# A change to a kernel

A Trainium2 kernel in raw Bass. Each change is traced through the code before it is run; then its result is given, and at the end why.

## The inputs

From the reference program:

~~~python
D_MODEL = 1024
BATCH = 1
SEQ = 512
DEPTH = 2
GRID_W = 64
CTX_LEN = 256
HEAD_DIM = 64
N_MIXERS = 4
N_HEADS = D_MODEL // HEAD_DIM
GROUP_HEADS = N_HEADS // N_MIXERS
GROUP_W = GROUP_HEADS * HEAD_DIM
D_MIX = N_MIXERS * GROUP_W
CHUNK = 64
DN_CONV = 3
NA_KH = 8
NA_KW = 16
DF_HEAD_DIM = HEAD_DIM // 2
Q_BLOCK = 128
ROPE_BASE = 10000.0
D_FF = 2816
FFN_CONV = 3
EPS = 1e-6
DN_W = 4 * GROUP_W + 4 * GROUP_HEADS
NA_W = 3 * GROUP_W
DF_W = 3 * GROUP_W
HG_W = 5 * GROUP_W
P_IN = DN_W + NA_W + DF_W + HG_W
kernel_name = "hybrid_parallel_group_diffusion_block"
_drawn_inputs = setup_inputs
def setup_inputs(seed: int = 0) -> dict:
    key = jax.random.key(seed)
    ks = jax.random.split(key, 24)
    f32 = jnp.float32
    nrm = lambda k, shape, s: jax.random.normal(k, shape, f32) * s
    gain = lambda k, shape: 1.0 + 0.02 * jax.random.normal(k, shape, f32)
    dt = jnp.exp(jax.random.uniform(ks[10], (DEPTH, 2, GROUP_HEADS), f32, math.log(1e-3), math.log(1e-1)))
    return {
        "x": nrm(ks[0], (BATCH, SEQ, D_MODEL), 1.0),
        "c": nrm(ks[1], (BATCH, D_MODEL), 1.0),
        "ctx": nrm(ks[2], (BATCH, CTX_LEN, D_MODEL), 1.0),
        "c_ctx": nrm(ks[3], (D_MODEL,), 1.0),
        "w_ada": nrm(ks[4], (DEPTH, D_MODEL, 6 * D_MODEL), 0.5 * D_MODEL ** -0.5),
        "b_ada": nrm(ks[5], (DEPTH, 6 * D_MODEL), 0.02),
        "norm1_w": gain(ks[6], (DEPTH, D_MODEL)),
        "norm2_w": gain(ks[7], (DEPTH, D_MODEL)),
        "w_in": nrm(ks[8], (DEPTH, D_MODEL, P_IN), D_MODEL ** -0.5),
        "dn_conv_w": nrm(ks[9], (DEPTH, DN_CONV, 3 * GROUP_W), DN_CONV ** -0.5),
        "dn_a_log": jnp.log(jax.random.uniform(ks[11], (DEPTH, 2, GROUP_HEADS), f32, 1.0, 16.0)),
        "dn_dt_bias": dt + jnp.log(-jnp.expm1(-dt)),
        "dn_norm_w": gain(ks[12], (DEPTH, HEAD_DIM)),
        "na_rpb": nrm(ks[13], (DEPTH, GROUP_HEADS, 2 * NA_KH - 1, 2 * NA_KW - 1), 0.02),
        "df_lambda": nrm(ks[14], (DEPTH, 4, DF_HEAD_DIM), 0.1),
        "df_norm_w": gain(ks[15], (DEPTH, 2 * DF_HEAD_DIM)),
        "hg_lb_raw": nrm(ks[16], (DEPTH, 2, GROUP_W), 0.1),
        "hg_norm_w": gain(ks[17], (DEPTH, HEAD_DIM)),
        "w_out": nrm(ks[18], (DEPTH, D_MIX, D_MODEL), D_MIX ** -0.5),
        "w_up": nrm(ks[19], (DEPTH, D_MODEL, 2 * D_FF), D_MODEL ** -0.5),
        "ffn_conv_w": nrm(ks[20], (DEPTH, FFN_CONV, D_FF), FFN_CONV ** -0.5),
        "w_down": nrm(ks[21], (DEPTH, D_FF, D_MODEL), D_FF ** -0.5),
        "final_norm_w": gain(ks[22], (D_MODEL,)),
    }
def setup_inputs(seed=0):
    import zlib
    import numpy as np
    out = dict(_drawn_inputs(seed))
    spreads = {}
    factors = {'norm1_w': 6.572,
     'norm2_w': 6.422,
     'dn_norm_w': 8.0,
     'na_rpb': 64.0,
     'df_lambda': 3.155,
     'df_norm_w': 64.0,
     'hg_lb_raw': 7.949,
     'hg_norm_w': 8.0,
     'final_norm_w': 8.055}
    for name, (base, spread) in spreads.items():
        noise = np.random.default_rng([zlib.crc32(name.encode()), seed]).standard_normal(out[name].shape)
        drawn = base * np.exp(spread * noise) if base else spread * noise
        out[name] = __import__('jax').numpy.asarray(drawn.astype(out[name].dtype))
    for name, factor in factors.items():
        out[name] = (out[name] * factor).astype(out[name].dtype)
    return out
~~~

## The kernel

This version passes the check below. Parts that the changes do not touch are left out, as marked.

~~~python
import math
from contextlib import ExitStack
from itertools import chain
import numpy as np
import concourse.bass as bass
from concourse import mybir
P = 128
DM = 1024
KT = DM // P
LAT, CTX = 512, 256
T = LAT + CTX
TT = T // P
CT = CTX // P
SEG = ((0, CTX), (CTX, T))
DEPTH = 2
GW = 256
HD = 64
NH = 4
CH = 64
DFF = 2816
FT = DFF // P
P_IN = 3856
EPS = 1e-6
LEVELS = 6
NEG = -1e30
GRID = 64
C_ID, C_MEAN, C_BLK, C_ROT = 0, 128, 256, 384
C_NEG = 512
C_INC = 768
C_AJ = 1024
C_NAM = 1278
C_CHK = 1342
C_EPS, C_ONE = 1344, 1345
C_COS, C_SIN, C_SCAN = 1346, 1858, 2370
NC_ = C_SCAN + T
W_N1, W_N2, W_BADA, W_DNC, W_FFC = 0, 8, 16, 64, 82
W_ALOG, W_DTB, W_DNN, W_DFN, W_HGN = 148, 156, 164, 228, 292
W_LAM, W_LB, W_RPB, W_BA = 356, 484, 492, 548
NW = W_BA + KT * 16
COL = dict(dnq=0, dnk=256, dnv=512, dng=768, naq=1040, nak=1296, nav=1552, dfq=1808, dfk=2064,
           dfv=2320, hgq=2576, hgv=2832, hgf=3088, hgb=3344, hgg=3600)
COL_BA = 1024
# ... lines 43 to 113 left out
    lb = np.asarray(a["hg_lb_raw"]).reshape(DEPTH, 2, 2, P).transpose(3, 0, 1, 2).reshape(P, 8)
# ... lines 115 to 124 left out
INPUTS = ["x", "c", "ada", "win", "wout", "wup", "wdn", "small", "fin", "const", "masks"]
# ... lines 126 to 128 left out
    def unit(into=None, **u):
        units.append(u)
        if into is None:
            steps.append(("unit", u))
        else:
            fills[into].append(u)
    def group(l, g):
        names = [["dnq", "dnk", "dnv", "dng"], ["hgf", "hgb", "hgq", "hgv", "hgg"],
                 ["naq", "nak", "nav"], ["dfq", "dfk", "dfv"]][g]
        return l, g, names
    def emit_group(l, g, names, into=None):
        base = (g % 2) * ZG
        fm, tm = 0, 0
# ... lines 142 to 153 left out
        last = l == DEPTH - 1
# ... lines 155 to 199 left out
EARLY = 6
MIXERS = ("dn", "hg", "na", "df")
OTHERS, LASTS = (0, 1, 2, 3, 6, 7), (4, 5)
FMPOS = dict(dnq=0, dnk=1 * 2, dnv=2 * 2, hgq=0, hgf=2, hgb=4, naq=0, nak=2, dfq=0, dfk=2)
ZG = 6 * T + 2 * TT * GW
PARTS = ((0, 12), (12, 22))
SLOT = KT * GW
SLOTS = 3
# ... lines 208 to 232 left out
DN_PE = ["tr", "R", "kb", "kk", "kq", "N"] + [f"{x}{i}" for i in range(5) for x in "XY"] + \
        [f"{x}{j}" for j in range(2) for x in "KVO"]
DN_ACT = ["init", "kbT", "exp"] + [f"X{i}" for i in range(5)] + ["V0", "V1"]
DN_DVE = ["kb", "R", "NT", "at", "M"] + [f"L{i}" for i in range(5)] + ["R0", "S0", "R1", "S1", "O"]
HG_WT = ["E"] + [f"M{i}" for i in range(1, LEVELS + 1)]
HG_LV = [f"L{i}" for i in range(LEVELS + 1)]
HG_P = [f"P{i}" for i in range(LEVELS + 1)]
HG_C = ["C0", "C1"]
HG_U = ["U0", "U1", "O"]
# ... lines 242 to 255 left out
def planned(units, points):
    plan = [[] for _ in range(points)]
    n = sum(len(u["banks"]) for u in units)
    assert n <= points, (n, points)
    at = 0
    for u in units:
        if u["kind"] == "ada":
            plan[min(at * points // n, points - 1)].append((u, [None]))
        for b in u["banks"]:
            plan[at * points // n].append((u, [b]))
            at += 1
    return plan
class Turns:
    def __init__(self, chain):
        self.chain, self.counts, self.last = chain, {}, None
    def __call__(self, sem=None):
        sem = self.chain if sem is None else sem
        self.counts[sem.name] = self.counts.get(sem.name, 0) + 1
        self.last = (sem, self.counts[sem.name])
        return sem, 1
PR_PE = [f"n{i}" for i in range(4)] + ["cum"]
PR_ACT = [f"{x}{i}" for i in range(6) for x in "ms"] + [f"{x}{i}" for i in range(4) for x in "qr"] + ["b1", "b2", "b3"]
PR_DVE = [f"c{i}" for i in range(6)] + [f"l{i}" for i in range(4)] + ["b1", "b2", "b3", "b4"]
HP_ACT = ["lb1", "lb2"] + [f"{x}{i}" for i in range(4) for x in "ek"]
HP_DVE = ["lb1", "lb2"] + [f"{x}{i}" for i in range(4) for x in "clb"]
DP_PE = [f"r{i}" for i in range(4)]
DP_DVE = ["d"] + [f"r{i}" for i in range(4)] + ["lam"]
def at(order, n, name):
    return n * len(order) + order.index(name) + 1
def at2(order, n, name, d):
    return 2 * (n * len(order) + order.index(name)) + d + 1
def hybrid_backbone(nc, A, out):
    fp32, bf16, u8 = mybir.dt.float32, mybir.dt.bfloat16, mybir.dt.uint8
    ALU = mybir.AluOpType
    ACT = mybir.ActivationFunctionType
    AX = mybir.AxisListType
    MUL, ADD, SUB, MAX, MIN = ALU.mult, ALU.add, ALU.subtract, ALU.max, ALU.min
# ... lines 293 to 296 left out
    with ctx:
        def sb(name, cols, dt=fp32):
            return ctx.enter_context(nc.sbuf_tensor(name, [P, cols], dt))
        def sem(name):
            return ctx.enter_context(nc.semaphore(name))
        X = sb("residual", KT * T)
        H = sb("normed", KT * T)
        Y = sb("mixed", KT * T)
        Z = sb("projected", 2 * ZG)
        RING = sb("ring", SLOTS * SLOT)
        SC = sb("silu_c", 2 * DM)
        JUNK = sb("junk", DM, bf16)
        CST = sb("constants", NC_)
        MSK = sb("level_masks", 2 * (LEVELS + 1) * P, u8)
        SM = sb("small", DEPTH * NW)
        FIN = sb("final_w", KT)
        MOD = sb("modulation", DEPTH * 2 * 48)
        AB = sb("norm_gain", 5 * 2 * KT)
        LBV = sb("lower_bounds", 16)
        ST = sb("stats", 192)
        SCR = sb("scratch", 5120)
        PS = ctx.enter_context(nc.psum_tensor("psum", [P, 8 * 512], fp32))
        def bank(b, a=0, e=512):
            return PS[:, 512 * b + a:512 * b + e]
        def seg3(t, n, w=T):
            return t.rearrange("p (n w) -> p n w", n=n, w=w)
        Xv, Hv, Yv = seg3(X[:, :], KT), seg3(H[:, :], KT), seg3(Y[:, :], KT)
        IDN = CST[:, C_ID:C_ID + P]
        cc = lambda c, n=1: CST[:, c:c + n]
        sm = lambda l, c, n=1: SM[:, l * NW + c:l * NW + c + n]
# ... lines 327 to 346 left out
        prep_pe, prep_act, prep_dve = sem("prep_pe"), sem("prep_act"), sem("prep_dve")
# ... lines 348 to 352 left out
        hp_act, hp_dve = sem("hg_prep_act"), sem("hg_prep_dve")
# ... lines 354 to 358 left out
        pe_chain, act_chain, dve_chain = sem("pe_chain"), sem("act_chain"), sem("dve_chain")
        N_LOADS = 7
# ... lines 361 to 369 left out
        def slot(u, n=SLOT):
            o = (u["r"] % SLOTS) * SLOT
            return RING[:, o:o + n]
        def weights(u):
            return arrived[u["r"] % SLOTS], 16 * (u["r"] // SLOTS + 1)
# ... lines 375 to 400 left out
        ORD = ([0, 1, 2, 3, 4, 5], [1, 0, 5, 4, 3, 2])
        YS = 2 * T
        def dn_buf(d, name, n):
            off = dict(kb=0, rhs=0, kbT=256, vn=256, vb=512, kdec=768, D=1024, X=1024, t=1024, NT=1536,
                       at=2048, Tm=2560, TTm=3072)[name]
            return Y[:, YS + off:YS + off + n] if d == 0 else SCR[:, 1536 + off:1536 + off + n]
        O = SCR[:, 0:TT * GW]
        DNS = [Y[:, YS + 3584 + 128 * d:YS + 3712 + 128 * d] for d in range(2)]
        BAO = YS + 3840
        ba = lambda i: Y[:, BAO + 48 * i:BAO + 48 * (i + 1)]
        BETA, NBETA, LOGA, G, EG, EDEC, NEGB, TOT, EGL = 2, 3, 4, 5, 6, 7, 8, 9, 10
        PRB = SCR[:, 1536:1536 + 3 * T]
        FFG = [Y[:, p * 2 * T:(p + 1) * 2 * T] for p in range(2)]
        FFC = [Y[:, (p + 2) * 2 * T:(p + 3) * 2 * T] for p in range(2)]
        NSQ = [SCR[:, p * T:(p + 1) * T] for p in range(2)]
        RSTD = SCR[:, 2 * T:3 * T]
        HB = lambda d, f: Y[:, (2 + 2 * d + f) * T:(3 + 2 * d + f) * T]
        HGZ = 6 * T + TT * GW
        HE = [w.rearrange("p (l n) -> p l n", l=LEVELS) for w in (Y[:, 6 * T:8 * T], Z[:, 4 * T:6 * T])]
        QKT = [SCR[:, 1536 + 512 * i:2048 + 512 * i] for i in range(3)]
        ATT = [SCR[:, 3072:3584], SCR[:, 4608:5120]]
        HQB = [SCR[:, 3584:3840], Z[:, HGZ:HGZ + 256]]
        HKE = [SCR[:, 3840:4096], Z[:, HGZ + 256:HGZ + 512]]
        HKT = [SCR[:, 4096:4352], Z[:, HGZ + 512:HGZ + 768]]
        HGS = [SCR[:, 4352 + 128 * d:4480 + 128 * d] for d in range(2)]
        HDE = [ST[:, 96 + 4 * d:100 + 4 * d] for d in range(2)]
        NAB = SCR[:, 1536:3328]
        NPT = [SCR[:, 3328 + T * i:3328 + T * (i + 1)] for i in range(2)]
        NP_ = [Y[:, (4 + i) * T:(5 + i) * T] for i in range(2)]
        DPP = [SCR[:, 1536 + 1536 * i:3072 + 1536 * i] for i in range(2)]
        DPT = [Y[:, (4 + i) * T:(5 + i) * T] for i in range(2)]
        region = {"dn": 0, "hg": ZG, "na": 0, "df": ZG}
        fm = lambda g, f: Z[:, region[g] + f * T:region[g] + (f + 1) * T]
# ... lines 434 to 444 left out
        def part(st, i, j=0):
            return parts0[st] + (i + 1 if st[0] == "na" else 2 * i + j + 1)
        def new_pair(st, i):
            todo = items[st][1]
            return st[0] == "na" and i < len(todo) and todo[i][0] % 2 == 0 and (i == 0 or todo[i - 1][0] != todo[i][0])
        def points(st):
            return {"dn": 5 + 4 * TT, "hg": 4 + 4 * TT}.get(st[0]) or len(items[st][1]) + 2
# ... lines 452 to 459 left out
        YT = {"dn": 0, "na": 2, "df": 4, "hg": 6}
        before = {st: sum((TT - posts[m][2]) // 2 for m in mixers[:i]) for i, st in enumerate(mixers)}
# ... lines 462 to 492 left out
        def _(pe):
# ... lines 494 to 540 left out
            def norm(ni, segs):
                pe.wait_ge(rstd_ready, ni)
                for k in range(KT):
                    pe.wait_ge(sq_ready, KT * ni + k + 1)
                    for i, (a, e) in enumerate(segs):
                        last = mm(bank(2 + i, 0, e - a), cc(C_MEAN, P), NSQ[k % 2][:, a:e],
                                  start=k == 0, stop=k == KT - 1)
                    last.then_inc(*own(sq_used))
            def dn(l):
                for _ in range(5):
                    yield True
                for i in range(4):
                    pe.wait_ge(prep_act, at(PR_ACT, l, f"q{i}"))
                    mm(bank(2, 0, CTX), cc(C_BLK, P), PRB[:, (i % 2) * T:(i % 2) * T + CTX], start=True, stop=True)
                    mm(bank(3), cc(C_BLK, P), PRB[:, (i % 2) * T + CTX:(i % 2 + 1) * T], start=True, stop=True).then_inc(*own(prep_pe))
                pe.wait_ge(prep_dve, at(PR_DVE, l, "b2"))
                LG = ba(LOGA).rearrange("p (t d h) -> p t d h", t=TT, d=2)
                gp = bank(4, 0, 48).rearrange("p (t d h) -> p t d h", t=TT, d=2)
                for d in range(2):
                    mm(gp[:, :, d, :], cc(C_INC + d * P, P), LG[:, :, d, :], start=True, stop=True)
                mm(bank(4, 48, 96), cc(C_BLK, P), ba(LOGA), start=True, stop=True)
                for t in range(TT):
                    for d in range(2):
                        for hp in range(2):
                            o = 96 + ((t * 2 + d) * 2 + hp) * 2
                            for h in range(2):
                                last = mm(bank(4, o, o + 2)[64 * h:64 * h + 64, :],
                                          LG[:, t, d, 2 * hp + h:2 * hp + h + 1].to_broadcast([P, HD]),
                                          cc(C_CHK, 2), start=True, stop=True)
                last.then_inc(*own(prep_pe))
                pe.wait_ge(prep_dve, at(PR_DVE, l, "b4"))
                pe.wait_ge(prep_act, at(PR_ACT, l, "b3"))
                for n in range(TT):
                    g = TT * l + n
                    A, B, C = [bank(2), bank(5)], [bank(3), bank(6)], [bank(4), bank(7)]
                    tile = [ORD[d][n] for d in range(2)]
                    cols = [slice(t * P, (t + 1) * P) for t in tile]
                    def done(ins):
                        ins.then_inc(*own(dn_pe))
                    def by_rows(product):
                        for odd in range(2):
                            if odd:
                                last.then_inc(*own())
                                pe.wait_ge(*own.last)
                            for h in (odd, odd + 2):
                                last = product(h, slice(64 * odd, 64 * odd + 64))
                        done(last)
# ... lines 588 to 657 left out
                            def read(h, r):
                                for w in range(2):
                                    f = (2 if w == 0 else 0) + h // 2
                                    o = w * GW + h * HD
                                    last = mm(A[d][rows, o:o + HD], fm("dn", f)[r, t0:t0 + 64],
                                              DNS[d][r, (h // 2) * HD:(h // 2 + 1) * HD], start=True, stop=True)
                                return last
# ... lines 665 to 775 left out
                def bias(hp):
                    for rnd in range(4):
                        gi = 4 * (2 * l + hp) + rnd
                        if rnd >= 2:
                            pe.wait_ge(bias_dve, gi - 1)
                        for k in range(16):
                            s = 63 - (rnd * 16 + k)
                            last = mm(bank(2 + 2 * (rnd % 2), k * 28, (k + 1) * 28), CST[0:64, C_AJ + s:C_AJ + s + P],
                                      SM[0:64, l * NW + W_RPB + hp * 28:l * NW + W_RPB + (hp + 1) * 28],
                                      start=True, stop=True)
                        last.then_inc(*own(bias_pe))
                def scores(i, j):
                    h, t = todo[i]
                    s = 64 * (h % 2) + 32 * j
                    r = slice(s, s + (64 if na else 32))
                    qq = fm(kind, h // 2)[r, t * P:(t + 1) * P]
                    kk = fm(kind, 2 + h // 2)
                    b0 = 512 * (2 + 2 * ((i0 + i) % 2 if na else j))
                    if t >= CT:
                        mm(PS[:, b0:b0 + LAT], qq, kk[r, CTX:T], start=True, stop=True)
                    mm(PS[:, b0 + LAT:b0 + T], qq, kk[r, 0:CTX], start=True, stop=True).then_inc(*own(at_s))
                def keys_of(i):
                    return [(o, (o + CT) if o < 4 else o - 4) for o in (range(6) if todo[i][1] >= CT else (4, 5))]
                def values(i):
                    h, g = todo[i][0], i0 + i
                    pt = (NPT if na else DPT)[g % 2]
                    pe.wait_ge(at_pt, g + 1)
                    kts = keys_of(i)
                    for o, kt in kts:
                        last = mm(pv_b, pt[:, o * P:(o + 1) * P], v[:, kt * GW + h * HD:kt * GW + (h + 1) * HD],
                                  start=o == kts[0][0], stop=o == kts[-1][0])
                    last.then_inc(*own(at_pv))
                def transposes(i):
                    g = i0 + i
                    prob = NP_[g % 2] if na else DPP[g % 2][:, 0:T]
                    pe.wait_ge(at_p, g + 1)
                    pe.wait_ge(at_o, g)
                    for o, _ in keys_of(i):
                        last = tr(tr_b[:, o * P:(o + 1) * P], prob[:, o * P:(o + 1) * P], IDN)
                    last.then_inc(*own(at_tr))
# ... lines 816 to 837 left out
            def df(st):
                l = st[1]
                for i in range(4):
                    mm(bank(2 + i), cc(C_ROT, P), fm("df", i)[:, CTX:T], start=True, stop=True).then_inc(*own(dp_pe))
                pe.wait_ge(dp_dve, at(DP_DVE, l, "lam"))
                yield from attend(st)
# ... lines 844 to 881 left out
        def _(act):
# ... lines 883 to 917 left out
            def rsqrt(dst, src, scale=1.0, last=None):
                af(dst, src, ACT.Ln, bias=eps, scale=scale).then_inc(*own())
                act.wait_ge(*own.last)
                af(dst, dst, ACT.Exp, scale=-0.5).then_inc(*own(last))
            def norm(ni, segs, l):
# ... lines 923 to 930 left out
                for i, (a, e) in enumerate(segs):
                    af(RSTD[:, a:e], bank(2 + i, 0, e - a), ACT.Ln, bias=eps).then_inc(*own())
                act.wait_ge(*own.last)
                af(RSTD[:, a0:T], RSTD[:, a0:T], ACT.Exp, scale=-0.5).then_inc(*own(rstd_ready))
                if l == DEPTH:
                    return
# ... lines 937 to 942 left out
            def dn(l):
                P3 = lambda i: PRB[:, i * T:(i + 1) * T]
                for f in range(6):
                    if f >= 2:
                        act.wait_ge(prep_act, at(PR_ACT, l, f"s{f - 2}"))
                    af(P3(f % 2), fm("dn", f), ACT.Copy, scale=sm(l, W_DNC + f * 3 + 1)).then_inc(*own(prep_act))
                    act.wait_ge(prep_dve, at(PR_DVE, l, f"c{f}"))
                    af(fm("dn", f), P3(f % 2), ACT.Silu).then_inc(*own(prep_act))
                    if f < 5:
                        yield
                for f in range(4):
                    act.wait_ge(prep_act, at(PR_ACT, l, f"s{f if f > 3 else 5}"))
                    if f >= 2:
                        act.wait_ge(prep_pe, at(PR_PE, l, f"n{f - 2}"))
                    af(P3(f % 2), fm("dn", f), ACT.Square).then_inc(*own(prep_act))
                    act.wait_ge(prep_pe, at(PR_PE, l, f"n{f}"))
                    if f:
                        act.wait_ge(prep_dve, at(PR_DVE, l, f"l{f - 1}"))
                    af(P3(2)[:, 0:CTX], bank(2, 0, CTX), ACT.Ln, bias=eps).then_inc(*own())
                    af(P3(2)[:, CTX:T], bank(3), ACT.Ln, bias=eps).then_inc(*own())
                    act.wait_ge(*own.last)
                    af(P3(2), P3(2), ACT.Exp, scale=-0.5).then_inc(*own(prep_act))
                act.wait_ge(prep_dve, at(PR_DVE, l, "b1"))
                af(ba(BETA), ba(NEGB), ACT.Exp, scale=-1.0).then_inc(*own())
                af(ba(EDEC), ba(EG), ACT.Exp, scale=-1.0).then_inc(*own())
                af(ba(TOT)[:, 0:8], sm(l, W_ALOG, 8), ACT.Exp).then_inc(*own())
                act.wait_ge(*own.last)
                af(ba(EDEC), ba(EDEC), ACT.Ln, bias=one).then_inc(*own(prep_act))
                act.wait_ge(prep_pe, at(PR_PE, l, "cum"))
                af(ba(G), bank(4, 0, 48), ACT.Copy).then_inc(*own())
                af(ba(TOT), bank(4, 48, 96), ACT.Copy).then_inc(*own())
                af(ba(EG), bank(4, 0, 48), ACT.Exp).then_inc(*own())
                af(ba(EGL), bank(4, 96, 144), ACT.Exp).then_inc(*own(prep_act))
                act.wait_ge(prep_dve, at(PR_DVE, l, "b3"))
                af(ba(EDEC), ba(EDEC), ACT.Exp).then_inc(*own(prep_act))
                for n in range(TT):
                    g = TT * l + n
                    B, A = [bank(3), bank(6)], [bank(2), bank(5)]
                    for d in range(2):
# ... lines 982 to 989 left out
                    for d in range(2):
                        act.wait_ge(dn_dve, at2(DN_DVE, g, "R", d))
                        af(dn_buf(d, "D", 512), dn_buf(d, "D", 512), ACT.Exp).then_inc(*own(dn_act))
                    yield
                    for i in range(5):
# ... lines 995 to 1004 left out
                            rows = slice(64 * c, 64 * c + 64)
                            af(dn_buf(d, "vn", 256)[rows, :], B[d][rows, 0:256], ACT.Copy).then_inc(*own(dn_act))
            def hg(l):
                E1, L2 = PRB[:, 0:T], PRB[:, T:2 * T]
                act.wait_ge(hp_dve, at(HP_DVE, l, "lb1"))
                af(ST[:, 108:116], ST[:, 108:116], ACT.Exp).then_inc(*own(hp_act))
                act.wait_ge(hp_dve, at(HP_DVE, l, "lb2"))
                af(LBV[:, 4:8], LBV[:, 4:8], ACT.Ln).then_inc(*own(hp_act))
                act.wait_ge(*own.last)
                for i in range(4):
                    F = fm("hg", 2 + i)
                    act.wait_ge(hp_dve, at(HP_DVE, l, f"c{i}"))
                    if i:
                        act.wait_ge(hp_dve, at(HP_DVE, l, f"l{i - 1}"))
                    af(E1, F, ACT.Exp, scale=-1.0).then_inc(*own())
                    act.wait_ge(*own.last)
                    af(L2, E1, ACT.Ln, scale=LBV[:, i:i + 1], bias=one).then_inc(*own())
                    af(E1, E1, ACT.Ln, bias=one).then_inc(*own(hp_act))
                    act.wait_ge(hp_dve, at(HP_DVE, l, f"l{i}"))
                    af(F, F, ACT.Exp, scale=-1.0, bias=LBV[:, 4 + i:5 + i]).then_inc(*own(hp_act))
                    yield
                def decays(q, n, d):
                    t = ORD[d][n]
                    he = [Y[:, 6 * T:8 * T], Z[:, 4 * T:6 * T]][d]
                    act.wait_ge(hg_diff, q + 1)
                    af(he, he, ACT.Abs).then_inc(*own())
                    act.wait_ge(*own.last)
                    af(he, he, ACT.Exp, scale=-1.0).then_inc(*own())
                    if q >= 2:
                        act.wait_ge(hg_chunk, at(HG_C, q - 2, "C1"))
                        act.wait_ge(hg_state, at(HG_U, q - 2, "U1"))
                    hbt = Y[:, (2 + 2 * d) * T:(4 + 2 * d) * T].rearrange("p (f n) -> p f n", f=2)[:, :, t * P:(t + 1) * P]
                    af(HQB[d].rearrange("p (f n) -> p f n", f=2), hbt, ACT.Exp).then_inc(*own())
                    ed = 63 if d == 0 else 0
                    bl = hbt.rearrange("p f (c j) -> p f c j", c=2)[:, :, :, ed]
                    af(HDE[d].rearrange("p (f c) -> p f c", f=2), bl, ACT.Exp).then_inc(*own())
                    af(HKE[d], HKE[d], ACT.Exp, scale=-1.0).then_inc(*own(hg_exp))
                for n in range(TT):
                    for d in range(2):
                        q = 2 * (TT * l + n) + d
                        if n == d == 0:
                            decays(q, n, d)
                        act.wait_ge(hg_tr, q + 1)
                        if q >= 2:
                            act.wait_ge(hg_chunk, at(HG_C, q - 2, "C1"))
                        af(HKT[d], bank(2, 0, 256), ACT.Copy).then_inc(*own(hg_kt))
                        yield
                        if (n, d) != (TT - 1, 1):
                            decays(q + 1, n + d, 1 - d)
                        yield
# ... lines 1055 to 1079 left out
                def evac(i):
                    g = i0 + i
                    a = 0 if todo[i][1] >= CT else LAT
                    act.wait_ge(at_tr, g + 1)
                    if i >= 2:
                        act.wait_ge(at_pv, g - 1)
                    af((NPT if na else DPT)[g % 2][:, a:T], PS[:, 6 * 512 + a:6 * 512 + T], ACT.Copy).then_inc(*own(at_pt))
# ... lines 1087 to 1093 left out
            def df(st):
                act.wait_ge(dp_dve, at(DP_DVE, st[1], "d"))
                af(ST[:, 36:38], ST[:, 34:36], ACT.Exp).then_inc(*own(dp_act))
                yield from attend(st)
# ... lines 1098 to 1139 left out
        def _(dve):
# ... lines 1141 to 1143 left out
            def taps(dst, src, w, a, e, sem_=None):
                dve.wait_ge(*own.last)
                stt(dst[:, a + 1:e], src[:, a:e - 1], w(0), dst[:, a + 1:e], MUL, ADD).then_inc(*own())
                dve.wait_ge(*own.last)
                stt(dst[:, a:e - 1], src[:, a + 1:e], w(2), dst[:, a:e - 1], MUL, ADD).then_inc(*own(sem_))
            def gemm_unit(u, some=None):
# ... lines 1150 to 1171 left out
                for b in some or u["banks"]:
# ... lines 1173 to 1182 left out
                    else:
                        m = 2 * u["u"] + f if k == "out" else u["m"]
                        gate = mod(l, 0 if a == 0 else 1, (16 if k == "out" else 40) + m)
                        dve.wait_ge(*own.last)
                        stt(Xv[:, m, a:e], ps, gate, Xv[:, m, a:e], MUL, ADD).then_inc(*own(gemm_dve))
            def norm(ni, segs, l):
                for i, (a, e) in enumerate(segs):
# ... lines 1190 to 1192 left out
                    else:
                        dve.wait_ge(*own.last)
                        stt(g, mod(l, 0 if a == 0 else 1, 8 if ni % 2 == 0 else 32, KT), 1.0,
                                  sm(l, W_N1 if ni % 2 == 0 else W_N2, KT), ADD, MUL).then_inc(*own())
                dve.wait_ge(*own.last)
                dve.wait_ge(rstd_ready, ni + 1)
                for k in range(KT):
                    for i, (a, e) in enumerate(segs):
                        g = AB[:, (2 * ni + i) * KT + k:(2 * ni + i) * KT + k + 1]
                        last = stt(Hv[:, k, a:e], Xv[:, k, a:e], g, RSTD[:, a:e], MUL, MUL)
                        last.then_inc(*own(scaled if i == len(segs) - 1 else None))
            def dn(l):
                for f in range(6):
                    dve.wait_ge(prep_act, at(PR_ACT, l, f"m{f}"))
                    dst = PRB[:, (f % 2) * T:(f % 2 + 1) * T]
                    w = lambda tap: sm(l, W_DNC + f * 3 + tap)
                    taps(dst, fm("dn", f), w, 0, CTX)
                    taps(dst, fm("dn", f), w, CTX, T, prep_dve)
                    if f < 5:
                        yield
                for f in range(4):
                    dve.wait_ge(prep_act, at(PR_ACT, l, f"r{f}"))
                    stt(fm("dn", f), fm("dn", f), HD ** -0.5 if f < 2 else 1.0, PRB[:, 2 * T:3 * T], MUL, MUL).then_inc(*own(prep_dve))
                raw = Y[:, BAO:BAO + 96].rearrange("p (t g h) -> p t g h", t=TT, g=4)
                as48 = lambda i: ba(i).rearrange("p (t d h) -> p t d h", t=TT, d=2)
                at8 = lambda i: ba(i).rearrange("p (t g) -> p t g", t=TT)
                raw8 = Y[:, BAO:BAO + 96].rearrange("p (t g) -> p t g", t=TT)
                ts(at8(NEGB), raw8[:, :, 0:8], -80.0, None, MAX).then_inc(*own())
                tt(at8(G), raw8[:, :, 8:16], sm(l, W_DTB, 8)[:, None, :].to_broadcast([P, TT, 8]), ADD).then_inc(*own())
                dve.wait_ge(*own.last)
                stt(ba(EG), ba(G), -1.0, ba(G), MUL, MAX).then_inc(*own(prep_dve))
                dve.wait_ge(prep_act, at(PR_ACT, l, "b1"))
                v.tensor_scalar_add(ba(BETA), ba(BETA), 1.0).then_inc(*own())
                stt(ba(G), ba(G), 0.0, ba(EDEC), MAX, ADD).then_inc(*own())
                dve.wait_ge(*own.last)
                v.reciprocal(ba(BETA), ba(BETA)).then_inc(*own())
                dve.wait_ge(*own.last)
                v.tensor_scalar_mul(ba(NBETA), ba(BETA), -1.0).then_inc(*own())
                stt(at8(LOGA), at8(G), -1.0, ba(TOT)[:, None, 0:8].to_broadcast([P, TT, 8]), MUL, MUL).then_inc(*own(prep_dve))
                dve.wait_ge(prep_act, at(PR_ACT, l, "b2"))
                tt(ba(EDEC), ba(TOT), ba(G), SUB).then_inc(*own(prep_dve))
                stt(ba(NEGB), ba(EG), -1.0, ba(BETA), MUL, MUL).then_inc(*own())
                v.memset(Y[:, YS + 3584:YS + 3840], 0.0).then_inc(*own(prep_dve))
                dve.wait_ge(prep_act, at(PR_ACT, l, "b3"))
                for n in range(TT):
                    g = TT * l + n
                    A, B, C = [bank(2), bank(5)], [bank(3), bank(6)], [bank(4), bank(7)]
                    tile = [ORD[d][n] for d in range(2)]
                    def col(i, d):
                        return ba(i)[:, tile[d] * 8 + d * 4:tile[d] * 8 + d * 4 + 4]
                    def over(i, d, rows=slice(0, P)):
                        c = col(i, d)[rows, :]
                        return c[:, :, None].to_broadcast([c.shape[0], NH, HD])
# ... lines 1246 to 1266 left out
                    def grow(dst, lv, d, src, transposed, sem_=None):
                        m = mask(d if transposed else 1 - d, lv)
                        v.copy_predicated(h4(dn_buf(d, dst, 512)), four(m), h4(src)).then_inc(*own(sem_))
# ... lines 1270 to 1283 left out
                    for j in range(2):
# ... lines 1285 to 1294 left out
                        for d in range(2):
                            c = j if d == 0 else 1 - j
                            dve.wait_ge(dn_pe, at2(DN_PE, g, f"O{j}", d))
                            for hp in range(2):
                                S = DNS[d][:, hp * HD:(hp + 1) * HD]
# ... lines 1300 to 1302 left out
                    for d in range(2):
# ... lines 1304 to 1308 left out
                        if first:
                            tt(o, t, C[d][:, 0:256], ADD).then_inc(*own(dn_dve))
                        else:
                            tt(t, t, C[d][:, 0:256], ADD).then_inc(*own())
                            dve.wait_ge(*own.last)
                            tt(o, t, o, ADD).then_inc(*own(dn_dve))
            def hg(l):
                E1, L2, LF = PRB[:, 0:T], PRB[:, T:2 * T], PRB[:, 2 * T:3 * T]
                raw = [sm(i, W_LB, 8)[:, 4 * i:4 * i + 4] for i in range(DEPTH)]
                e = ST[:, 108:116]
                tt(ST[:, 104:108], raw[0], raw[1], MAX).then_inc(*own())
                dve.wait_ge(*own.last)
                for i in range(DEPTH):
                    tt(e[:, 4 * i:4 * i + 4], raw[i], ST[:, 104:108], SUB).then_inc(*own(hp_dve if i else None))
                dve.wait_ge(hp_act, at(HP_ACT, l, "lb1"))
                tt(ST[:, 104:108], e[:, 0:4], e[:, 4:8], ADD).then_inc(*own())
                dve.wait_ge(*own.last)
                v.reciprocal(ST[:, 104:108], ST[:, 104:108]).then_inc(*own())
                dve.wait_ge(*own.last)
                for i in range(DEPTH):
                    tt(e[:, 4 * i:4 * i + 4], e[:, 4 * i:4 * i + 4], ST[:, 104:108], MUL).then_inc(*own())
                dve.wait_ge(*own.last)
                if l == 0:
                    tt(LBV[:, 0:4], e[:, 0:4], e[:, 0:4], SUB).then_inc(*own())
                else:
                    tt(LBV[:, 0:4], e[:, 0:4], e[:, 4:8], ADD).then_inc(*own())
                    dve.wait_ge(*own.last)
                    tt(LBV[:, 0:4], LBV[:, 0:4], e[:, 0:4], SUB).then_inc(*own())
                dve.wait_ge(*own.last)
                ts(LBV[:, 4:8], LBV[:, 0:4], -1.0, 1.0, MUL, ADD).then_inc(*own())
                dve.wait_ge(*own.last)
                ts(LBV[:, 4:8], LBV[:, 4:8], 1e-18, None, MAX).then_inc(*own(hp_dve))
                for i in range(4):
                    F = fm("hg", 2 + i)
                    d, f = i // 2, i % 2
                    ts(F, F, -40.0, None, MAX).then_inc(*own(hp_dve))
                    dve.wait_ge(hp_act, at(HP_ACT, l, f"e{i}"))
                    tt(LF, L2, E1, SUB).then_inc(*own())
                    tt(F, F, E1, ADD).then_inc(*own(hp_dve))
                    hb, lf = HB(d, f), LF
                    if d == 1:
                        hb, lf = hb[:, ::-1], LF[:, ::-1]
                    dve.wait_ge(*own.last)
                    v.tensor_tensor_scan(hb, cc(C_SCAN, T), lf, 0.0, MUL, ADD).then_inc(*own(hp_dve))
                    yield
                v.memset(SCR[:, 4352:4608], 0.0).then_inc(*own())
                dve.wait_ge(*own.last)
                dve.wait_ge(hp_act, at(HP_ACT, l, "k3"))
                two = lambda ap: ap.rearrange("p (f n) -> p f n", f=2)
                qk = Z[:, ZG:ZG + 6 * T].rearrange("p (x f n) -> p x f n", x=3, f=2)
                def differences(q, n, d):
                    t = ORD[d][n]
                    hb2 = Y[:, (2 + 2 * d) * T:(4 + 2 * d) * T].rearrange("p (f n) -> p f n", f=2)[:, :, t * P:(t + 1) * P]
                    for lv in range(1, LEVELS + 1):
# ... lines 1363 to 1365 left out
                        tt(two(HE[d][:, lv - 1, :]).rearrange("p f (b j) -> p f b j", j=2 * s), w,
                                 m.to_broadcast([P, 2, P // (2 * s), 2 * s]), SUB).then_inc(*own())
                    w = hb2.rearrange("p f (c j) -> p f c j", c=2)
                    m = w[:, :, :, 63:64] if d == 0 else w[:, :, :, 0:1]
                    if q >= 2:
                        dve.wait_ge(hg_tr, q - 1)
                    tt(two(HKE[d]).rearrange("p f (c j) -> p f c j", c=2), w, m.to_broadcast([P, 2, 2, 64]), SUB).then_inc(*own(hg_diff))
                def operands(n, d):
                    cs = slice(ORD[d][n] * P, (ORD[d][n] + 1) * P)
                    return qk[:, 0, :, cs], qk[:, 1 + d, :, cs]
                def factors(q, n, d):
                    qs, ks = operands(n, d)
                    dve.wait_ge(hg_exp, q + 1)
                    tt(two(HQB[d]), two(HQB[d]), qs, MUL).then_inc(*own())
                    tt(two(HKE[d]), two(HKE[d]), ks, MUL).then_inc(*own(hg_weighed))
                def weigh(q, n, d, lv):
                    qs, ks = operands(n, d)
                    g = (LEVELS + 1) * q + lv
                    if lv >= 4:
                        dve.wait_ge(hg_level, at(HG_LV, q, f"L{lv - 3}"))
                    elif q:
                        dve.wait_ge(hg_level, at(HG_LV, q - 1, f"L{lv + 3}"))
                    dst = QKT[lv % 3].rearrange("p (x f n) -> p x f n", x=2, f=2)
                    E = two(HE[d][:, lv - 1, :])
                    tt(dst[:, 0], qs, E, MUL).then_inc(*own())
                    tt(dst[:, 1], ks, E, MUL).then_inc(*own(hg_weighed))
                def take(q, d, lv):
                    dve.wait_ge(hg_level, at(HG_LV, q, f"L{lv}"))
                    dve.wait_ge(*own.last)
                    v.copy_predicated(h4(ATT[d]), four(mask(d, lv)), h4(bank(3 + ((LEVELS + 1) * q + lv) % 3))).then_inc(*own(hg_taken))
                def update(q, d, j):
                    c = j if d == 0 else 1 - j
                    dve.wait_ge(hg_chunk, at(HG_C, q, f"C{j}"))
                    for f in range(2):
                        S = HGS[d][:, f * HD:(f + 1) * HD]
                        stt(S, S, HDE[d][:, 2 * f + c:2 * f + c + 1], bank(7, f * HD, (f + 1) * HD), MUL, ADD).then_inc(*own(hg_state if f else None))
                def output(n, d):
                    t = ORD[d][n]
                    o = O[:, t * GW:(t + 1) * GW]
                    if ORD[1 - d].index(t) > n or (ORD[1 - d].index(t) == n and d == 0):
                        v.tensor_copy(o, bank(6, 0, 256)).then_inc(*own(hg_state))
                    else:
                        tt(o, o, bank(6, 0, 256), ADD).then_inc(*own(hg_state))
# ... lines 1409 to 1454 left out
                def bias(hp):
                    for rnd in range(4):
                        gi = 4 * (2 * l + hp) + rnd
                        dve.wait_ge(bias_pe, gi + 1)
                        if rnd == 0:
                            dve.wait_ge(*own.last)
                        src = bank(2 + 2 * (rnd % 2), 0, 448).rearrange("p (k x) -> p k x", k=16)
                        dst = NAB.rearrange("p (x k) -> p k x", k=GRID)[:, rnd * 16:(rnd + 1) * 16, :]
                        m = cc(C_NAM + rnd * 16, 16)[:, :, None].to_broadcast([P, 16, 28])
                        tt(dst, src, m, ADD).then_inc(*own(bias_dve))
                    dve.wait_ge(*own.last)
# ... lines 1466 to 1510 left out
                def outs(i):
                    h, t = todo[i]
                    g = i0 + i
                    s = stat(g)
                    dve.wait_ge(at_pv, g + 1)
                    dve.wait_ge(*own.last)
                    v.tensor_scalar_mul(O[:, t * GW + h * HD:t * GW + (h + 1) * HD], bank(7, 256, 256 + HD),
                                              s[:, 6:7] if na else s[:, 4:5]).then_inc(*own(at_o))
# ... lines 1519 to 1590 left out
_OUT = (P, KT, LAT)
def kernel(**inputs):
# ... lines 1593 to 1598 left out
    for name in INPUTS:
        a = arrays[name]
        aps[name] = nc.dram_tensor(f"in_{name}", a.shape, _mybir.dt.from_np(a.dtype), kind="ExternalInput").ap()
    out = nc.dram_tensor("out_0", _OUT, _mybir.dt.float32, kind="ExternalOutput").ap()
# ... lines 1603 to 1607 left out
~~~

## The check

Each version is built for the chip and then run in the instruction-level simulator with its race detector on. The run must end, and the outputs must be finite and agree with the reference within bounds. A version can fail by a data race, a semaphore race, a deadlock, NaN or inf, wrong values, a read of memory that it has not written, or a refusal by the build. The simulator fills memory that was never written with NaN and refuses most reads of bytes that still belong to an earlier tile.

## Change 1, to the kernel above

~~~diff
--- before.py
+++ after.py
@@ -274,10 +274,10 @@
         self.last = (sem, self.counts[sem.name])
         return sem, 1
 PR_PE = [f"n{i}" for i in range(4)] + ["cum"]
-PR_ACT = [f"{x}{i}" for i in range(6) for x in "ms"] + [f"{x}{i}" for i in range(4) for x in "qr"] + ["b1", "b2", "b3"]
+PR_ACT = [f"{x}{i}" for i in range(6) for x in "ms"] + [f"{x}{i}" for x in "qr" for i in range(4)] + ["b1", "b2", "b3"]
 PR_DVE = [f"c{i}" for i in range(6)] + [f"l{i}" for i in range(4)] + ["b1", "b2", "b3", "b4"]
-HP_ACT = ["lb1", "lb2"] + [f"{x}{i}" for i in range(4) for x in "ek"]
-HP_DVE = ["lb1", "lb2"] + [f"{x}{i}" for i in range(4) for x in "clb"]
+HP_ACT = ["lb1", "lb2"] + [f"{x}{i}" for x in "ek" for i in range(4)]
+HP_DVE = ["lb1", "lb2"] + [f"c{i}" for i in range(4)] + [f"{x}{i}" for i in range(4) for x in "lb"]
 DP_PE = [f"r{i}" for i in range(4)]
 DP_DVE = ["d"] + [f"r{i}" for i in range(4)] + ["lam"]
 def at(order, n, name):
@@ -410,6 +410,8 @@
         ba = lambda i: Y[:, BAO + 48 * i:BAO + 48 * (i + 1)]
         BETA, NBETA, LOGA, G, EG, EDEC, NEGB, TOT, EGL = 2, 3, 4, 5, 6, 7, 8, 9, 10
         PRB = SCR[:, 1536:1536 + 3 * T]
+        ROWS4 = [PRB[:, i * T:(i + 1) * T] for i in range(3)] + [SCR[:, 1536 + 3 * T:1536 + 4 * T]]
+        SUMS = [(bank(2 + 5 * (i // 2), CTX * (i % 2), CTX * (i % 2) + CTX), bank(3 + i)) for i in range(4)]
         FFG = [Y[:, p * 2 * T:(p + 1) * 2 * T] for p in range(2)]
         FFC = [Y[:, (p + 2) * 2 * T:(p + 3) * 2 * T] for p in range(2)]
         NSQ = [SCR[:, p * T:(p + 1) * T] for p in range(2)]
@@ -417,6 +419,7 @@
         HB = lambda d, f: Y[:, (2 + 2 * d + f) * T:(3 + 2 * d + f) * T]
         HGZ = 6 * T + TT * GW
         HE = [w.rearrange("p (l n) -> p l n", l=LEVELS) for w in (Y[:, 6 * T:8 * T], Z[:, 4 * T:6 * T])]
+        HGE = [Y[:, 6 * T:7 * T], Y[:, 7 * T:8 * T], Z[:, 4 * T:5 * T], Z[:, 5 * T:6 * T]]
         QKT = [SCR[:, 1536 + 512 * i:2048 + 512 * i] for i in range(3)]
         ATT = [SCR[:, 3072:3584], SCR[:, 4608:5120]]
         HQB = [SCR[:, 3584:3840], Z[:, HGZ:HGZ + 256]]
@@ -551,9 +554,10 @@
                     yield True
                 for i in range(4):
                     pe.wait_ge(prep_act, at(PR_ACT, l, f"q{i}"))
-                    mm(bank(2, 0, CTX), cc(C_BLK, P), PRB[:, (i % 2) * T:(i % 2) * T + CTX], start=True, stop=True)
-                    mm(bank(3), cc(C_BLK, P), PRB[:, (i % 2) * T + CTX:(i % 2 + 1) * T], start=True, stop=True).then_inc(*own(prep_pe))
+                    mm(SUMS[i][0], cc(C_BLK, P), ROWS4[i][:, 0:CTX], start=True, stop=True)
+                    mm(SUMS[i][1], cc(C_BLK, P), ROWS4[i][:, CTX:T], start=True, stop=True).then_inc(*own(prep_pe))
                 pe.wait_ge(prep_dve, at(PR_DVE, l, "b2"))
+                pe.wait_ge(prep_act, at(PR_ACT, l, "r3"))
                 LG = ba(LOGA).rearrange("p (t d h) -> p t d h", t=TT, d=2)
                 gp = bank(4, 0, 48).rearrange("p (t d h) -> p t d h", t=TT, d=2)
                 for d in range(2):
@@ -951,17 +955,17 @@
                     if f < 5:
                         yield
                 for f in range(4):
-                    act.wait_ge(prep_act, at(PR_ACT, l, f"s{f if f > 3 else 5}"))
-                    if f >= 2:
-                        act.wait_ge(prep_pe, at(PR_PE, l, f"n{f - 2}"))
-                    af(P3(f % 2), fm("dn", f), ACT.Square).then_inc(*own(prep_act))
-                    act.wait_ge(prep_pe, at(PR_PE, l, f"n{f}"))
-                    if f:
-                        act.wait_ge(prep_dve, at(PR_DVE, l, f"l{f - 1}"))
-                    af(P3(2)[:, 0:CTX], bank(2, 0, CTX), ACT.Ln, bias=eps).then_inc(*own())
-                    af(P3(2)[:, CTX:T], bank(3), ACT.Ln, bias=eps).then_inc(*own())
-                    act.wait_ge(*own.last)
-                    af(P3(2), P3(2), ACT.Exp, scale=-0.5).then_inc(*own(prep_act))
+                    act.wait_ge(prep_act, at(PR_ACT, l, "s5"))
+                    af(ROWS4[f], fm("dn", f), ACT.Square).then_inc(*own(prep_act))
+                for f in range(4):
+                    act.wait_ge(prep_pe, at(PR_PE, l, f"n{f | 1}"))
+                    af(ROWS4[f][:, 0:CTX], SUMS[f][0], ACT.Ln, bias=eps).then_inc(*own())
+                    af(ROWS4[f][:, CTX:T], SUMS[f][1], ACT.Ln, bias=eps).then_inc(*own())
+                act.wait_ge(*own.last)
+                for f in range(4):
+                    af(ROWS4[f], ROWS4[f], ACT.Exp, scale=-0.5).then_inc(*own(prep_act))
+                act.wait_ge(hp_dve, at(HP_DVE, l, "lb1"))
+                af(ST[:, 108:116], ST[:, 108:116], ACT.Exp).then_inc(*own(hp_act))
                 act.wait_ge(prep_dve, at(PR_DVE, l, "b1"))
                 af(ba(BETA), ba(NEGB), ACT.Exp, scale=-1.0).then_inc(*own())
                 af(ba(EDEC), ba(EG), ACT.Exp, scale=-1.0).then_inc(*own())
@@ -975,6 +979,8 @@
                 af(ba(EGL), bank(4, 96, 144), ACT.Exp).then_inc(*own(prep_act))
                 act.wait_ge(prep_dve, at(PR_DVE, l, "b3"))
                 af(ba(EDEC), ba(EDEC), ACT.Exp).then_inc(*own(prep_act))
+                act.wait_ge(hp_dve, at(HP_DVE, l, "lb2"))
+                af(LBV[:, 4:8], LBV[:, 4:8], ACT.Ln).then_inc(*own(hp_act))
                 for n in range(TT):
                     g = TT * l + n
                     B, A = [bank(3), bank(6)], [bank(2), bank(5)]
@@ -1005,24 +1011,22 @@
                             rows = slice(64 * c, 64 * c + 64)
                             af(dn_buf(d, "vn", 256)[rows, :], B[d][rows, 0:256], ACT.Copy).then_inc(*own(dn_act))
             def hg(l):
-                E1, L2 = PRB[:, 0:T], PRB[:, T:2 * T]
-                act.wait_ge(hp_dve, at(HP_DVE, l, "lb1"))
-                af(ST[:, 108:116], ST[:, 108:116], ACT.Exp).then_inc(*own(hp_act))
-                act.wait_ge(hp_dve, at(HP_DVE, l, "lb2"))
-                af(LBV[:, 4:8], LBV[:, 4:8], ACT.Ln).then_inc(*own(hp_act))
                 act.wait_ge(*own.last)
                 for i in range(4):
+                    act.wait_ge(hp_dve, at(HP_DVE, l, f"c{i}"))
+                    af(HGE[i], fm("hg", 2 + i), ACT.Exp, scale=-1.0).then_inc(*own())
+                yield
+                act.wait_ge(*own.last)
+                for i in range(4):
+                    af(ROWS4[i], HGE[i], ACT.Ln, scale=LBV[:, i:i + 1], bias=one).then_inc(*own())
+                    af(HGE[i], HGE[i], ACT.Ln, bias=one).then_inc(*own(hp_act))
+                    if i % 2:
+                        yield
+                for i in range(4):
                     F = fm("hg", 2 + i)
-                    act.wait_ge(hp_dve, at(HP_DVE, l, f"c{i}"))
-                    if i:
-                        act.wait_ge(hp_dve, at(HP_DVE, l, f"l{i - 1}"))
-                    af(E1, F, ACT.Exp, scale=-1.0).then_inc(*own())
-                    act.wait_ge(*own.last)
-                    af(L2, E1, ACT.Ln, scale=LBV[:, i:i + 1], bias=one).then_inc(*own())
-                    af(E1, E1, ACT.Ln, bias=one).then_inc(*own(hp_act))
                     act.wait_ge(hp_dve, at(HP_DVE, l, f"l{i}"))
                     af(F, F, ACT.Exp, scale=-1.0, bias=LBV[:, 4 + i:5 + i]).then_inc(*own(hp_act))
-                    yield
+                yield
                 def decays(q, n, d):
                     t = ORD[d][n]
                     he = [Y[:, 6 * T:8 * T], Z[:, 4 * T:6 * T]][d]
@@ -1201,7 +1205,35 @@
                         g = AB[:, (2 * ni + i) * KT + k:(2 * ni + i) * KT + k + 1]
                         last = stt(Hv[:, k, a:e], Xv[:, k, a:e], g, RSTD[:, a:e], MUL, MUL)
                         last.then_inc(*own(scaled if i == len(segs) - 1 else None))
+            def bounds_shifted(l):
+                e = ST[:, 108:116]
+                raw = [sm(i, W_LB, 8)[:, 4 * i:4 * i + 4] for i in range(DEPTH)]
+                tt(ST[:, 104:108], raw[0], raw[1], MAX).then_inc(*own())
+                dve.wait_ge(*own.last)
+                for i in range(DEPTH):
+                    tt(e[:, 4 * i:4 * i + 4], raw[i], ST[:, 104:108], SUB).then_inc(*own(hp_dve if i else None))
+            def bounds(l):
+                e = ST[:, 108:116]
+                dve.wait_ge(hp_act, at(HP_ACT, l, "lb1"))
+                tt(ST[:, 104:108], e[:, 0:4], e[:, 4:8], ADD).then_inc(*own())
+                dve.wait_ge(*own.last)
+                v.reciprocal(ST[:, 104:108], ST[:, 104:108]).then_inc(*own())
+                dve.wait_ge(*own.last)
+                for i in range(DEPTH):
+                    tt(e[:, 4 * i:4 * i + 4], e[:, 4 * i:4 * i + 4], ST[:, 104:108], MUL).then_inc(*own())
+                dve.wait_ge(*own.last)
+                if l == 0:
+                    tt(LBV[:, 0:4], e[:, 0:4], e[:, 0:4], SUB).then_inc(*own())
+                else:
+                    tt(LBV[:, 0:4], e[:, 0:4], e[:, 4:8], ADD).then_inc(*own())
+                    dve.wait_ge(*own.last)
+                    tt(LBV[:, 0:4], LBV[:, 0:4], e[:, 0:4], SUB).then_inc(*own())
+                dve.wait_ge(*own.last)
+                ts(LBV[:, 4:8], LBV[:, 0:4], -1.0, 1.0, MUL, ADD).then_inc(*own())
+                dve.wait_ge(*own.last)
+                ts(LBV[:, 4:8], LBV[:, 4:8], 1e-18, None, MAX).then_inc(*own(hp_dve))
             def dn(l):
+                bounds_shifted(l)
                 for f in range(6):
                     dve.wait_ge(prep_act, at(PR_ACT, l, f"m{f}"))
                     dst = PRB[:, (f % 2) * T:(f % 2 + 1) * T]
@@ -1212,7 +1244,7 @@
                         yield
                 for f in range(4):
                     dve.wait_ge(prep_act, at(PR_ACT, l, f"r{f}"))
-                    stt(fm("dn", f), fm("dn", f), HD ** -0.5 if f < 2 else 1.0, PRB[:, 2 * T:3 * T], MUL, MUL).then_inc(*own(prep_dve))
+                    stt(fm("dn", f), fm("dn", f), HD ** -0.5 if f < 2 else 1.0, ROWS4[f], MUL, MUL).then_inc(*own(prep_dve))
                 raw = Y[:, BAO:BAO + 96].rearrange("p (t g h) -> p t g h", t=TT, g=4)
                 as48 = lambda i: ba(i).rearrange("p (t d h) -> p t d h", t=TT, d=2)
                 at8 = lambda i: ba(i).rearrange("p (t g) -> p t g", t=TT)
@@ -1233,6 +1265,7 @@
                 tt(ba(EDEC), ba(TOT), ba(G), SUB).then_inc(*own(prep_dve))
                 stt(ba(NEGB), ba(EG), -1.0, ba(BETA), MUL, MUL).then_inc(*own())
                 v.memset(Y[:, YS + 3584:YS + 3840], 0.0).then_inc(*own(prep_dve))
+                bounds(l)
                 dve.wait_ge(prep_act, at(PR_ACT, l, "b3"))
                 for n in range(TT):
                     g = TT * l + n
@@ -1313,44 +1346,25 @@
                             dve.wait_ge(*own.last)
                             tt(o, t, o, ADD).then_inc(*own(dn_dve))
             def hg(l):
-                E1, L2, LF = PRB[:, 0:T], PRB[:, T:2 * T], PRB[:, 2 * T:3 * T]
-                raw = [sm(i, W_LB, 8)[:, 4 * i:4 * i + 4] for i in range(DEPTH)]
-                e = ST[:, 108:116]
-                tt(ST[:, 104:108], raw[0], raw[1], MAX).then_inc(*own())
-                dve.wait_ge(*own.last)
-                for i in range(DEPTH):
-                    tt(e[:, 4 * i:4 * i + 4], raw[i], ST[:, 104:108], SUB).then_inc(*own(hp_dve if i else None))
-                dve.wait_ge(hp_act, at(HP_ACT, l, "lb1"))
-                tt(ST[:, 104:108], e[:, 0:4], e[:, 4:8], ADD).then_inc(*own())
-                dve.wait_ge(*own.last)
-                v.reciprocal(ST[:, 104:108], ST[:, 104:108]).then_inc(*own())
-                dve.wait_ge(*own.last)
-                for i in range(DEPTH):
-                    tt(e[:, 4 * i:4 * i + 4], e[:, 4 * i:4 * i + 4], ST[:, 104:108], MUL).then_inc(*own())
-                dve.wait_ge(*own.last)
-                if l == 0:
-                    tt(LBV[:, 0:4], e[:, 0:4], e[:, 0:4], SUB).then_inc(*own())
-                else:
-                    tt(LBV[:, 0:4], e[:, 0:4], e[:, 4:8], ADD).then_inc(*own())
-                    dve.wait_ge(*own.last)
-                    tt(LBV[:, 0:4], LBV[:, 0:4], e[:, 0:4], SUB).then_inc(*own())
-                dve.wait_ge(*own.last)
-                ts(LBV[:, 4:8], LBV[:, 0:4], -1.0, 1.0, MUL, ADD).then_inc(*own())
-                dve.wait_ge(*own.last)
-                ts(LBV[:, 4:8], LBV[:, 4:8], 1e-18, None, MAX).then_inc(*own(hp_dve))
+                for i in range(4):
+                    F = fm("hg", 2 + i)
+                    ts(F, F, -40.0, None, MAX).then_inc(*own(hp_dve))
+                yield
                 for i in range(4):
                     F = fm("hg", 2 + i)
                     d, f = i // 2, i % 2
-                    ts(F, F, -40.0, None, MAX).then_inc(*own(hp_dve))
                     dve.wait_ge(hp_act, at(HP_ACT, l, f"e{i}"))
-                    tt(LF, L2, E1, SUB).then_inc(*own())
-                    tt(F, F, E1, ADD).then_inc(*own(hp_dve))
-                    hb, lf = HB(d, f), LF
+                    tt(ROWS4[i], ROWS4[i], HGE[i], SUB).then_inc(*own())
+                    tt(F, F, HGE[i], ADD).then_inc(*own(hp_dve))
+                    hb, lf = HB(d, f), ROWS4[i]
                     if d == 1:
-                        hb, lf = hb[:, ::-1], LF[:, ::-1]
+                        hb, lf = hb[:, ::-1], lf[:, ::-1]
                     dve.wait_ge(*own.last)
                     v.tensor_tensor_scan(hb, cc(C_SCAN, T), lf, 0.0, MUL, ADD).then_inc(*own(hp_dve))
-                    yield
+                    if i % 2:
+                        yield
+                yield
+                dve.wait_ge(*own.last)
                 v.memset(SCR[:, 4352:4608], 0.0).then_inc(*own())
                 dve.wait_ge(*own.last)
                 dve.wait_ge(hp_act, at(HP_ACT, l, "k3"))
~~~

### Trace

1. Hunks in order.
   - Order lists: `PR_ACT` becomes q0..q3 then r0..r3. `HP_ACT` becomes e0..e3 then k0..k3. `HP_DVE` becomes c0..c3 then l0,b0,...,l3,b3.
   - New names: `ROWS4` (SCR 1536:4608), `SUMS` (banks 2–7), `HGE` (Y[4608:6144] and Z[3072:4608]).
   - PE `dn`: sums go into `SUMS` from `ROWS4`, plus a wait on r3.
   - ACT `dn`: squares, logs and exps are batched, and the lb1 Exp and lb2 Ln move in.
   - ACT `hg`: three batched passes.
   - DVE: `bounds_shifted` and `bounds` run in `dn`, and the multiply reads `ROWS4[f]`. DVE `hg` has its clamps first, paired yields, and an added wait before the memset.

2. Counts for prep_act. Each layer has 12+8+3 = 23. In layer 0, q0..q3 are 13..16, r0..r3 are 17..20 and b1..b3 are 21..23. ACT emits m,s six times, then four Squares `.then_inc(*own(prep_act))`, four Exps, then b1, b2, b3. Layer 1 starts at 24. The emission matches the list.

3. Counts for hp_dve. Per layer: lb1=1, lb2=2, c0..c3=3..6, l0=7, b0=8, ..., l3=13, b3=14. DVE emits one in `bounds_shifted` (only i=1 passes hp_dve), one at the end of `bounds`, four clamps, then `tt(F, F, HGE[i], ADD)` and the scan per i. Counts for hp_act: lb1=1, lb2=2, e=3..6, k=7..10. ACT emits Exp(ST), Ln(LBV), four HGE Lns, four F Exps. Both agree, and the 14 and 10 per layer are unchanged.

4. Banks. `SUMS[0]` = bank 2 cols 0:256 and bank 3; `SUMS[1]` = bank 2 cols 256:512 and bank 4; `SUMS[2]` = bank 7 cols 0:256 and bank 5; `SUMS[3]` = bank 7 cols 256:512 and bank 6. Each output has at most 512 fp32 and stays in one bank. Can PE write bank 2 for i=1 while ACT reads it for f=0? ACT waits `n{f | 1}`: n1 for f=0,1 and n3 for f=2,3. While ACT reads banks 2, 3, 4, PE can only be writing 7, 5, 6. The Trainium skill's PSUM page makes the collision unit bank × quadrant, and no pair shares one. The second `start=True` in bank 2 clears only bits, and the first group there is already complete.

5. Next writers of these banks. The cumulative products write bank 4, which ACT reads as `SUMS[1][1]`. The new `pe.wait_ge(prep_act, at(PR_ACT, l, "r3"))` comes after all eight Ln reads. Tile loops start later still. Banks 4–7 are newly used for the sums in preparation; could a filler gemm from the five `yield True` points still sit there unevacuated? `bank_table` and `gemm_unit` are partly unseen. The first sum waits q0, which follows s5, which follows c5. DVE emits c5 after its fifth yield, and ACT emits q0 after its fifth, so both engines' evacuations at those points precede.

6. `ROWS4` in `dn`. Square f=0 overwrites SCR 1536:2304, last read by Silu s4; `s5` is waited. Row 1 was read by s5 itself. Row 3 is SCR 3840:4608, within 5120. PE reads row i after q_i. ACT's Ln overwrites row f after n{f|1} ≥ n_f. The Exps follow `act.wait_ge(*own.last)`, the chain count of the last Ln, so all eight Lns are complete. DVE reads row f after r_f, written by the same-numbered Exp. The `dn_buf(1, ...)` buffers share this memory; ACT passes b3, and PE passes b4, both after l3 in DVE order. DVE's own reads come before its own writes.

7. Bounds moved into `dn`. DVE writes ST 104:116 and signals lb1 before its first yield. ACT waits lb1 after the row Exps, then Exp gives hp_act lb1. DVE's `bounds` waits that after b4. ACT waits lb2 after incrementing b3, while DVE waits b3 only after `bounds`. Is there a cycle? DVE needs hp_act lb1, which ACT issues before its b1 wait; ACT needs lb2, which needs nothing of ACT's b3. No cycle. `SM` is already read by DVE in `norm` through `sm(l, W_N1...)`. The arithmetic is textually the same, including the l==0 branch.

8. LBV reads in `hg`: `scale=LBV[:, i:i + 1]` was written by DVE before lb2, which ACT waited on in `dn`. `bias=LBV[:, 4 + i:5 + i]` was written by ACT's Ln. Is same-engine visibility still guarded, with `own.last` now naming another semaphore? The wait is on a later ACT instruction's completion, and the Trainium skill's PSUM page calls ScalarE's queue strict FIFO, with increments attached to completion. The entry wait in `hg` therefore covers it. For layer 1, DVE rewrites LBV after hp_act lb1 of layer 1, which lies behind every layer 0 ACT read.

9. `HGE` bytes. YS = 1536. `HGE[0]` = Y[4608:5376] covers TTm of d=0 (4608:5120) and DNS (5120:5376). `HGE[1]` = Y[5376:6144] covers BAO and every `ba`. `HGE[2:4]` covers dn's v at Z 4T:6T. ACT now writes these before the first hg yield. It waits c_i, which DVE issues after the final dn output. That output follows `O1` for both directions, so PE's reads of TTm, DNS and v are over, and DVE's reads of `ba` are earlier in its queue. The na fill puts q, k at 0:4T and v beyond 6T. `post` is left out, so a deferred dn post using these columns cannot be excluded by printed lines.

10. Removed wait. Formerly DVE in `hg` waited hp_act lb1 issued there, which also ordered ACT's filler evacuations before `ts(F, F, -40.0...)`. Could hgf or hgb, copied out by ACT, now be unordered? The group lists hgf, hgb first of five, ahead of hgq, hgv, hgg, and dn has 29 points. DVE's dn tile loop depends on ACT results up to the last tile (through PE's O after V copies), which lie behind early fills. Only the last fills would be exposed, and those are hgg or hgv, untouched by the clamps. `schedule` and `emit_group` are partly unseen, so this is not fully provable.

11. `hg` loops. i=0: ACT waits c0, writes `HGE[0]`, and so on to i=3. After the yield it waits own.last, then Ln to `ROWS4[0]`, then Ln in place with e0. DVE waits e0 (which implies c3, so its clamp has completed), subtracts, adds, waits own.last (l0) and scans. The scan reads `ROWS4[0]`, whose subtraction precedes l0 on the same engine. i=2 reverses through `lf[:, ::-1]`. i=3 repeats on `ROWS4[3]`. ACT's k_i waits l_i. All operands are SBUF fp32.

12. Yields: ACT has 1+2+1 = 4, DVE has 1+2+1 = 4, matching 4 + 4·TT. Before yield 1 ACT needs c3, issued before DVE's yield 1. Before DVE's yield 2 it needs e1, issued before ACT's yield 2; e3 is before yield 3. ACT's l3 need, before its yield 4, is met before DVE's yield 3. No cross-point cycle.

13. HGS memset at SCR 4352:4608 overlaps `ROWS4[3]` (3840:4608). The scan of i=3 reads it; the new `dve.wait_ge(*own.last)` stands behind the scan. `differences` writes HE after k3, when HGE readers on both engines have finished. HB occupies Y 2T:6T, disjoint from HGE.

14. Weighing: no fault appears in the printed lines. The riskiest access is ACT's early write of `HGE[0]` and `HGE[1]` over dn state, closed by `act.wait_ge(hp_dve, at(HP_DVE, l, f"c{i}"))`. Residual doubt is the unseen post and filler code. The forecast is a pass.

Verdict before the run: it passes the check (chance of passing: 83 in 100).

### Result

The version passed the check.

## Why change 1 passed

A near version failed with a data race:

~~~text
RaceCondition: Single-core race (core 0)
WRITE(scratch) without proper synchronization with prior op READ(scratch) which is DVE instruction #614, but this WRITE is only synchronized with DVE instructions through #613.
Prior Instruction I-14917 : DVE TensorScalarPtr wait:S[hg_prep_dve]>=13 out=[dt.float32@mixed_set+4607:[[6144, 128], [-1, 768]]] in=[dt.float32@constants_set+2370:[[3138, 128], [1, 768]], 0, dt.float32@scratch_set+4607:[[5120, 128], [-1, 768]]] op0=AluOpType.mult reverse0=False op1=AluOpType.add reverse1=False apply_transpose=False is_tensor_scalar_addr=False is_scalar_tensor_tensor=True is_tensor_tensor_scan=True negate_second_output=False  update:S[hg_prep_dve]++1
[cut]
~~~

From that version to this one:

~~~diff
--- before.py
+++ after.py
@@ -1365,4 +1365,5 @@
                         yield
                 yield
+                dve.wait_ge(*own.last)
                 v.memset(SCR[:, 4352:4608], 0.0).then_inc(*own())
                 dve.wait_ge(*own.last)
~~~

The easiest place to break is the memset that now follows the fourth gate row. `ROWS4[3]` is `SCR[:, 1536 + 3 * T:1536 + 4 * T]`, columns 3840:4608, and `v.memset(SCR[:, 4352:4608], 0.0)` clears its last 256. The last scan (i=3) reads that row through `lf[:, ::-1]`.

The added `dve.wait_ge(*own.last)` names a completion no earlier than the scan's own increment, so the read has ended before the clear begins.

The near version lacks only that line. Its message names the scan: input `scratch_set+4607` with step -1 and 768 elements, covering 3840:4608. It waits `S[hg_prep_dve]>=13`, which is l3 in layer 0, and increments to b3=14. It is instruction #614, while the write is ordered only through #613.

The deciding rule comes from the message: for this scan and the later memset, both on the Vector engine, the checker wants a semaphore wait between the read and the write. It is not shown for every pair on one engine: ACT's `af(ROWS4[i], HGE[i], ACT.Ln, ...)` and the in-place `af(HGE[i], HGE[i], ACT.Ln, ...)` after it have no wait between them, and the version passed. The Vector page reports stale same-engine reads after writes and does not settle this reverse order; the near version on a chip is not run.

The starting kernel needed no such wait. Its scan read `LF`, `PRB[:, 2 * T:3 * T]`, which is SCR 3072:3840 and clear of the memset.

The trace in hindsight. The forecast was right. Step 13 decided it: it found 4352:4608 inside row 3 and closed it with the added wait, which the near run confirms. Step 14 instead ranked `HGE[0]` and `HGE[1]` as riskiest.

The counts 23, 14 and 10 per layer, the bank pairs and the four yields recount correctly.

Step 6's "DVE's own reads come before its own writes" rests on queue order alone; the `own.last` waits after the l3 multiply close it. Steps 5, 9 and 10 lean on left-out `post`, `gemm_unit`, `schedule` and `emit_group`; the pass settles those doubts for the checker only.

To carry over. When a rewrite gives each loop trip its own scratch row, compare every new row with the buffers cleared right after the loop. As the near run shows, this checker can demand a completion wait between the last read and the clear even when both are on the Vector engine.
